# A change to a kernel

A Trainium2 kernel in raw Bass. Each change is traced through the code before it is run; then its result is given, and at the end why.

## The inputs

From the reference program:

~~~python
D_MODEL = 1024
BATCH = 1
SEQ = 256
DEPTH = 2
PLE_DIM = 256
ROPE_THETA = 500000.0
NORM_EPS = 1e-6
Q_BLOCK = 128
DA_HEADS = 4
DA_DQK = 64
DA_DV = 2 * DA_DQK
DA_ROT = DA_DQK // 4
SSD_HEADS = 8
SSD_HEADDIM = 64
SSD_DINNER = SSD_HEADS * SSD_HEADDIM
SSD_GROUPS = 2
SSD_DSTATE = 128
SSD_CONV = 4
SSD_CHUNK = 128
SSD_CONV_DIM = SSD_DINNER + 2 * SSD_GROUPS * SSD_DSTATE
GLA_HEADS = 4
GLA_DK = 64
GLA_DV = 128
GLA_GATE_RANK = 16
GLA_GATE_NORMALIZER = 16.0
GLA_CHUNK = 64
DA_WIDTH = DA_HEADS * DA_DV
GLA_WIDTH = GLA_HEADS * GLA_DV
MIX_WIDTH = DA_WIDTH + SSD_DINNER + GLA_WIDTH
D_FF = -(-8 * D_MODEL // (3 * 256)) * 256
IN_SIZES = (
    DA_HEADS * 2 * DA_DQK,
    DA_HEADS * 2 * DA_DQK,
    DA_WIDTH,
    SSD_DINNER,
    SSD_CONV_DIM,
    SSD_HEADS,
    GLA_HEADS * GLA_DK,
    GLA_HEADS * GLA_DK,
    GLA_WIDTH,
    GLA_WIDTH,
    GLA_GATE_RANK,
)
IN_COLS = sum(IN_SIZES)
IN_SPLITS = tuple(int(v) for v in np.cumsum(IN_SIZES)[:-1])
DEPTH_2 = 1
def setup_inputs(seed=0):
    out = dict(first_inputs(seed))
    for name, value in second_inputs(seed + 1).items():
        if name != "x":
            out[name + "_2"] = value
    return out
def setup_inputs(seed=0):
    import zlib
    import numpy as np
    out = dict(_drawn_inputs(seed))
    spreads = {}
    factors = {'da_q_norm': 3.383,
     'da_k_norm': 4.221,
     'da_lambda_q1': 2.843,
     'da_sub_norm': 3.709,
     'ssd_norm': 2.718,
     'gla_b_gate': 5.251,
     'gla_norm': 3.696,
     'norm1_g_2': 3.499,
     'hg_lower_bounds_2': 3.283,
     'hg_norm_g_2': 5.91,
     'conv_b_2': 3.985,
     'lru_b_r_2': 8.0,
     'lru_b_i_2': 7.051,
     'norm2_g_2': 3.295,
     'b_group_2': 4.441,
     'b_router_2': 5.323,
     'final_g_2': 2.818}
    for name, (base, spread) in spreads.items():
        noise = np.random.default_rng([zlib.crc32(name.encode()), seed]).standard_normal(out[name].shape)
        drawn = base * np.exp(spread * noise) if base else spread * noise
        out[name] = __import__('jax').numpy.asarray(drawn.astype(out[name].dtype))
    for name, factor in factors.items():
        out[name] = (out[name] * factor).astype(out[name].dtype)
    return out
~~~

## The kernel

This version passes the check below. Parts that the changes do not touch are left out, as marked.

~~~python
import math
from contextlib import ExitStack
import concourse.bass as bass
from concourse import mybir
import numpy as np
F32 = mybir.dt.float32
I32 = mybir.dt.int32
ACT = mybir.ActivationFunctionType
ALU = mybir.AluOpType
AX = mybir.AxisListType
P = 128
D = 1024
KD = D // P
SEQ = 256
NT = SEQ // P
DEPTH = 2
EPS = 1e-6
SLOT = 4096
NB = 3
NPS = 8
DA_H, DQK, DV, ROT = 4, 64, 128, 16
ROPE_THETA = 500000.0
SSD_H, SSD_P, SSD_N, SSD_G, CONV = 8, 64, 128, 2, 4
GLA_H, GLA_DK, GLA_DV, GLA_C, GLA_RANK = 4, 64, 128, 64, 16
D_FF = 2816
KF = D_FF // P
MIX = 1536
KM = MIX // P
COL = dict(q=0, k=512, v=1024, z=1536, xbc=2048, dt=3072, gq=3080, gk=3336, gv=3592, gg=4104, lr=4616)
NM = 16
NTOK = NM + SEQ
HG_H = 4
LB = 8
NG, EPG = 4, 8
NE = NG * EPG
DE = 512
KE = DE // P
SL = 64
PAIRS = NE // 2
MAX_PASSES = SEQ // SL
LEVELS = [64, 32, 16, 8, 4, 2, 1]
LAYER_TILES = [
    ("n1", 4), ("q", 2), ("k", 2), ("lr", 1), ("dt", 1), ("xbc", 4), ("qkT", 4), ("v", 2), ("sc", 8), ("gqk", 2), ("xbT", 3),
    ("z", 2), ("at", 3), ("pv", 2), ("cumc", 1), ("cumb", 4), ("cb", 1), ("gv", 2), ("gk", 1), ("gg", 2), ("yd", 2), ("st", 1),
    ("yo", 1), ("keT", 1), ("gst", 3), ("gat", 2), ("go", 2),
    ("mixT", 6), ("wo", 4), ("n2", 4), ("ffn", KF), ("dn", 4), ("n3", 4), ("pT", 1), ("pg", 4), ("pp", 4),
]
N_LEVELS = len(LEVELS) + 1
UNITS = 12
UNITS_AFTER = [[0, 1], [2, 3], [4, 5], [6, 7], [8], [9], [10], [11]]
SECOND_TILES = (
    [("m1", 4), ("mm", 1), ("hf", 4), ("hq", 2), ("hi", 3), ("hog", 2), ("lx", 8), ("hkm", 1), ("hk0", 1), ("hsm", 1), ("hs0", 1)]
    + [tile for i in range(N_LEVELS) for tile in [(("lev", i), 2)] + [(("unit", u), 1) for u in UNITS_AFTER[i]]]
    + [("ho", 2), ("oaT", 2), ("lr_r", 8), ("lr_i", 8), ("ua", 4), ("ub", 4), ("wo2", 4), ("m2", 4), ("rt", 1), ("rk", 1)]
)
def number_tiles():
    first, n = {}, 0
    for name, count in [("cp", 2)]:
        first[name] = n
        n += count
    for layer in range(DEPTH):
        for name, count in LAYER_TILES:
            first[name, layer] = n
            n += count
    for name, count in SECOND_TILES:
        first[name] = n
        n += count
    return first, n
TILE, N_TILES = number_tiles()
ROWS1 = 58
# ... lines 71 to 77 left out
def lambda_init(layer):
    return 0.8 - 0.6 * math.exp(-0.3 * layer)
def first_loads(d, layer):
    w = d["w_in"][layer].rearrange("(k p) n -> p k n", p=P)
    T = lambda name: TILE[name, layer]
    out = []
    def cols(c0, n, tile):
        out.append(([(0, KD, n, w[:, :, c0:c0 + n])], ("full", tile)))
    cols(COL["q"], 512, T("q") + 1)
    cols(COL["k"], 512, T("k") + 1)
    out.append(([(0, KD, 16, w[:, :, COL["lr"]:COL["lr"] + 16]), (KD * 16, KD, 8, w[:, :, COL["dt"]:COL["dt"] + 8])],
                ("full", T("dt"))))
    cols(COL["xbc"], 512, T("xbc") + 1)
    cols(COL["xbc"] + 512, 512, T("xbc") + 3)
# ... lines 92 to 99 left out
    for f in range(KF // 2):
        out.append(([(0, KD, 256, g[:, :, 256 * f:256 * f + 256]), (2048, KD, 256, u[:, :, 256 * f:256 * f + 256])],
                    ("full", T("ffn") + 2 * f + 1)))
    rows(out, d["w_ffn_down"][layer], KF, T("dn") + 3)
    rows(out, d["ple_w_gate"][layer], KD, T("pg") + 3)
    rows(out, d["ple_w_proj"][layer], 2, T("pp") + 3)
    return out
def rows(out, w, k_chunks, last_tile):
    v = w.rearrange("(k p) n -> p k n", p=P)
    for k in range(0, k_chunks, 4):
        n = min(4, k_chunks - k)
        out.append(([(0, n, D, v[:, k:k + n, :])], ("full", last_tile) if k + n == k_chunks else ("used",)))
def second_loads(d):
    w = d["w_in_2"][0].rearrange("(k p) n -> p k n", p=P)
    out = []
    for c0, tile in ((512, TILE["hf"] + 3), (0, TILE["hq"] + 1), (1024, TILE["hi"] + 2), (1536, TILE["hog"] + 1),
                     (2048, TILE["lx"] + 3), (2560, TILE["lx"] + 7), *[(3072 + 512 * i, TILE["unit", 2 * i + 1]) for i in range(UNITS // 2)]):
        out.append(([(0, KD, 512, w[:, :, c0:c0 + 512])], ("full", tile)))
    r = [(0, LB, P, d["lru_w_r_2"][0].rearrange("n i j -> i n j")), (1024, LB, P, d["lru_w_i_2"][0].rearrange("n i j -> i n j"))]
    out.append((r, ("full", TILE["lr_i"] + 7)))
    rows(out, d["w_up_a_2"][0], 4, TILE["ua"] + 3)
    v = d["w_up_b_2"][0].rearrange("(k p) n -> p k n", p=P)
    out.append(([(0, 4, D, v[:, 0:4, :])], ("full", TILE["ub"] + 3)))
    out.append(([(0, 4, D, v[:, 4:8, :])], ("full", TILE["ub"] + 3)))
    rows(out, d["w_out_2"][0], KD, TILE["wo2"] + 3)
    return out
def program(nc, d, out):
    LOADS = first_loads(d, 0) + first_loads(d, 1) + second_loads(d)
    n, freed = 0, []
    for _, by in LOADS:
        if by[0] == "used":
            n += 1
            freed.append(("used", n))
        else:
            freed.append(by)
    N_LOADS = len(LOADS)
    full_at, filled = [], [0] * NB
    for c, (parts, _) in enumerate(LOADS):
        filled[c % NB] += 16 * len(parts)
        full_at.append(filled[c % NB])
    with ExitStack() as ctx:
        def sb(name, shape, dt=F32):
            return ctx.enter_context(nc.sbuf_tensor(name, shape, dt))
        sems = {}
        def sem(name):
            if name not in sems:
                sems[name] = ctx.enter_context(nc.semaphore(name))
            return sems[name]
        ring = sb("weights", [P, NB, SLOT])
        h = sb("h", [P, NT, D])
        hmeta = sb("h_meta", [P, D])
        xT = sb("xT", [P, KM, NTOK])
        xn = sb("xn", [P, NT, D])
        mix = sb("mix", [P, NT, MIX])
# ... lines 154 to 164 left out
        neg = sb("neg", [P, P])
        lev = sb("lev", [P, 8, P])
        xi = sb("xi", [P, P], I32)
        xs_ = sb("xs_", [P, P], I32)
# ... lines 169 to 183 left out
        arena = sb("arena", [P, 22400])
        psum = [ctx.enter_context(nc.psum_tensor(f"bank{i}", [P, 512], F32)) for i in range(NPS)]
        class Carve:
            def __init__(self, at):
                self.at = at
            def take(self, *shape):
                n = int(np.prod(shape))
                v = arena[:, self.at:self.at + n]
                self.at += n
                assert self.at <= 22400, self.at
                if len(shape) == 2:
                    v = v.rearrange("p (a b) -> p a b", a=shape[0])
                elif len(shape) == 3:
                    v = v.rearrange("p (a b c) -> p a b c", a=shape[0], b=shape[1])
                elif len(shape) == 4:
                    v = v.rearrange("p (a b c e) -> p a b c e", a=shape[0], b=shape[1], c=shape[2])
                return v
# ... lines 201 to 236 left out
        lx = c.take(KD, NTOK + CONV - 1)
# ... lines 238 to 241 left out
        R = c.at
# ... lines 243 to 246 left out
        G = c.take(HG_H, SEQ)
        ke0 = c.take(HG_H, P)
        acc = c.take(NT, HG_H, P)
        S = c.take(2, HG_H, P)
# ... lines 251 to 257 left out
        wlev = mflat[:, 0:1024].rearrange("p (a b) -> p a b", a=HG_H)
        qlev = mflat[:, 1024:2048].rearrange("p (a b) -> p a b", a=HG_H)
        klev = mflat[:, 2048:3072].rearrange("p (a b) -> p a b", a=HG_H)
        oaT = mflat[:, 0:1024].rearrange("p (a b) -> p a b", a=4)
# ... lines 262 to 277 left out
        def bc1v(layer, name):
            o, n = BC1[name]
            return bc[:, layer * NBC1 + o:layer * NBC1 + o + n]
        def bc2v(name):
            o, n = BC2[name]
            return bc[:, o:o + n]
        def slot(ch, k, n, off=0):
            return ring[:, ch % NB, off:off + k * n].rearrange("p (k n) -> p k n", k=k)
        class Counts:
            def __init__(self):
                self.seen = {}
            def next(self, name, by=1):
                self.seen[name] = self.seen.get(name, 0) + by
                return self.seen[name]
        def psum_full(tile):
            return sem(f"psum_full{tile % NPS}")
        def psum_free(tile):
            return sem(f"psum_free{tile % NPS}")
        def fills(tile):
            return tile // NPS + 1
        def chunk_full(ch):
            return sem(f"chunk_full{ch % NB}")
        block = ctx.enter_context(nc.Block())
        def pair_full(b):
            return sem(f"pair_full{b}")
        def pair_free(b):
            return sem(f"pair_free{b}")
        @block.sync
        def _(sp):
            sp.dma_start(h[:, :, :], d["x"][0].rearrange("(t p) n -> p t n", p=P)).then_inc(sem("x_loaded"), 16)
            for ch, (parts, _) in enumerate(LOADS):
# ... lines 309 to 314 left out
                for off, k, nn, src in parts:
                    sp.dma_start(slot(ch, k, nn, off), src).then_inc(sem(f"chunk_full{ch % NB}"), 16)
            wg = d["w_gate_2"][0].rearrange("e (k p) n -> e p k n", p=P)
            wu = d["w_up_2"][0].rearrange("e (k p) n -> e p k n", p=P)
            wd = d["w_down_2"][0].rearrange("e (k p) n -> e p k n", p=P)
            wsrc = [(wg, 0, KD), (wu, 0, KD), (wg, 1, KD), (wu, 1, KD), (wd, 0, KE), (wd, 1, KE)]
            def expert_load(pair, c6):
                src, odd, k = wsrc[c6]
                if isinstance(pair, int):
                    v = src[2 * pair + odd]
                else:
                    v = src[bass.ds(pair * 2 + odd, 1)].rearrange("e p k n -> (e p) k n")
                sp.dma_start(expert_slot[c6].rearrange("p (k n) -> p k n", k=k), v).then_inc(sem(f"expert_chunk{c6}"), 16)
            def pair_loads(n, pair):
                sp.wait_ge(pair_full(3), n)
                expert_load(pair, 0)
                expert_load(pair, 1)
                sp.wait_ge(pair_full(0), n * 2)
                expert_load(pair, 2)
                expert_load(pair, 3)
                sp.wait_ge(sem("down0_used"), n)
                expert_load(pair, 4)
                sp.wait_ge(pair_full(2), n * 2)
                expert_load(pair, 5)
# ... lines 339 to 360 left out
        def _(g):
# ... lines 362 to 385 left out
            def rsqrt(cols):
                g.wait_ge(sem("power_asked"), n.next("power_asked"))
                g.tensor_tensor(st2[:, 0:cols], st1[:, 0:cols], mhalf[:, 0:cols], ALU.pow).then_inc(sem("power_done"), 1)
# ... lines 389 to 408 left out
            g.dma_start(bc2v("brt"), d["b_router_2"][0].rearrange("g e -> (g e)").partition_broadcast(P)).then_inc(sem("late_rows_loaded"), 16)
            g.memset(lx[:, :, 0:CONV - 1], 0.0).then_inc(sem("zeros"), 1)
            rsqrt(3)
            for i in range(len(LEVELS)):
                g.wait_ge(sem("w_ready"), n.next("w_ready"))
                if i:
                    g.wait_ge(psum_full(TILE["lev", i - 1] + 1), fills(TILE["lev", i - 1] + 1))
                else:
                    g.wait_ge(sem("h_norm"), n.next("h_norm"))
                g.tensor_tensor(klev, kT[:, :, NM:NTOK], wlev, ALU.mult).then_inc(sem("klev_ready"), 1)
            rsqrt(8)
            rsqrt(2)
# ... lines 421 to 424 left out
        def _(pe):
            n = Counts()
            mm = nc.tensor.matmul
            def claim(tile):
                if tile >= NPS:
                    pe.wait_ge(psum_free(tile - NPS), fills(tile - NPS))
                return psum[tile % NPS]
            def tokens_out(tile, ch, t0=NM):
                pe.wait_ge(chunk_full(ch), full_at[ch])
                w = slot(ch, KD, 512)
                for t in range(NT):
                    b = claim(tile + t)
                    for k in range(KD):
                        ins = mm(b[:, :], xT[:, k, t0 + P * t:t0 + P * t + P], w[:, k, :], start=(k == 0), stop=(k == KD - 1))
                    ins.then_inc(psum_full(tile + t), 1)
            def channels_out(tile, ch, n0, nt, per):
                pe.wait_ge(chunk_full(ch), full_at[ch])
                w = slot(ch, KD, 512)
                for m in range(4):
                    b = claim(tile + m // per)
                    o = (m % per) * nt
                    for k in range(KD):
                        ins = mm(b[:, o:o + nt], w[:, k, P * m:P * m + P], xT[:, k, n0:n0 + nt], start=(k == 0), stop=(k == KD - 1))
                    if m % per == per - 1:
                        ins.then_inc(psum_full(tile + m // per), 1)
            def transposes(tile, src, cols, q=P):
                b = claim(tile)
                for j, at in enumerate(cols):
                    ins = nc.tensor.transpose(b[:, q * j:q * j + q], src[0:q, at:at + P], ident[0:q, 0:q])
                ins.then_inc(psum_full(tile), 1)
            def norm_turns(tile, src):
                for t in range(NT):
                    for half in range(2):
                        transposes(tile + 2 * t + half, src[:, t, :], [512 * half + P * j for j in range(4)])
            def rows_out(tile, ch, k_chunks, lhs, mark):
                banks = [claim(tile + i) for i in range(4)]
                for k in range(k_chunks):
                    if k % 4 == 0:
                        pe.wait_ge(chunk_full(ch), full_at[ch])
                    kn = min(4, k_chunks - (k - k % 4))
                    w = slot(ch, kn, D)
# ... lines 466 to 482 left out
            for layer in range(DEPTH):
                T = lambda name: TILE[name, layer]
# ... lines 485 to 489 left out
                tokens_out(T("k"), ch + 1)
                pe.wait_ge(chunk_full(ch + 2), full_at[ch + 2])
                b = claim(T("lr"))
                w = slot(ch + 2, KD, 16)
# ... lines 494 to 640 left out
                for f in range(KF):
                    if f % 2 == 0:
                        pe.wait_ge(chunk_full(ch + f // 2), full_at[ch + f // 2])
                    b = claim(T("ffn") + f)
                    for q in range(2):
# ... lines 646 to 673 left out
            for i in range(5):
                pe.wait_ge(psum_free(TILE["m1"] + i), fills(TILE["m1"] + i))
            channels_out(TILE["hf"], ch, 0, NTOK, 1)
            channels_out(TILE["hq"], ch + 1, NM, SEQ, 2)
            tokens_out(TILE["hi"], ch + 2)
            b = claim(TILE["hi"] + 2)
            w = slot(ch + 2, KD, 512)
            for k in range(KD):
                ins = mm(b[0:NM, :], xT[:, k, 0:NM], w[:, k, :], start=(k == 0), stop=(k == KD - 1))
            ins.then_inc(psum_full(TILE["hi"] + 2), 1)
            tokens_out(TILE["hog"], ch + 3)
            channels_out(TILE["lx"], ch + 4, 0, NTOK, 1)
            channels_out(TILE["lx"] + 4, ch + 5, 0, NTOK, 1)
            pe.wait_ge(sem("ke_ready"), n.next("ke_ready"))
            b = claim(TILE["hkm"])
# ... lines 689 to 694 left out
            ins.then_inc(psum_full(TILE["hk0"]), 1)
            pe.wait_ge(psum_free(TILE["hkm"]), fills(TILE["hkm"]))
            pe.wait_ge(psum_free(TILE["hk0"]), fills(TILE["hk0"]))
            b = claim(TILE["hsm"])
            kem = wlev[0:NM, :, 0:P]
            for hh in range(HG_H):
                ins = mm(b[:, P * hh:P * hh + P], kem[:, hh, :], vt[0:NM, 2, P * hh:P * hh + P], start=True, stop=True)
            ins.then_inc(psum_full(TILE["hsm"]), 1)
            b = claim(TILE["hs0"])
            for hh in range(HG_H):
                ins = mm(b[:, P * hh:P * hh + P], ke0[:, hh, :], vt[:, 0, P * hh:P * hh + P], start=True, stop=True)
            ins.then_inc(psum_full(TILE["hs0"]), 1)
            for i in range(N_LEVELS):
                if i < len(LEVELS):
                    pe.wait_ge(sem("klev_ready"), n.next("klev_ready"))
                    pe.wait_ge(sem("qlev_ready"), n.next("qlev_ready"))
                    ka, qa = klev, qlev
                else:
                    ka, qa = kT[:, :, NM:NTOK], qT
                for t in range(NT):
                    tile = TILE["lev", i] + t
                    b = claim(tile)
                    for hh in range(HG_H):
                        ins = mm(b[:, P * hh:P * hh + P], ka[:, hh, P * t:P * t + P], qa[:, hh, P * t:P * t + P], start=True, stop=True)
                    ins.then_inc(psum_full(tile), 1)
                for u in UNITS_AFTER[i]:
                    uc = ch + 6 + u // 2
                    pe.wait_ge(chunk_full(uc), full_at[uc])
                    b = claim(TILE["unit", u])
                    for m in range(2):
                        for k in range(KD):
                            ins = mm(b[:, 256 * m:256 * m + 256], slot(uc, KD, 512)[:, k, P * (2 * (u % 2) + m):P * (2 * (u % 2) + m) + P],
                                     xT[:, k, NM:NTOK], start=(k == 0), stop=(k == KD - 1))
                    ins.then_inc(psum_full(TILE["unit", u]), 1)
            ch += 12
            pe.wait_ge(sem("inter_ready"), n.next("inter_ready"))
            for t in range(NT):
                b = claim(TILE["ho"] + t)
                for hh in range(HG_H):
                    mm(b[:, P * hh:P * hh + P], qlev[:, hh, P * t:P * t + P], S[:, t, hh, :], start=True, stop=False)
                    ins = mm(b[:, P * hh:P * hh + P], acc[:, t, hh, :], vt[:, t, P * hh:P * hh + P], start=False, stop=True)
                ins.then_inc(psum_full(TILE["ho"] + t), 1)
            pe.wait_ge(sem("oa_ready"), n.next("oa_ready"))
            for t in range(NT):
                transposes(TILE["oaT"] + t, oa[:, t, :], [P * j for j in range(4)])
            pe.wait_ge(sem("xc_ready"), n.next("xc_ready"))
            pe.wait_ge(chunk_full(ch), full_at[ch])
            for i, name in enumerate(("lr_r", "lr_i")):
                w = slot(ch, LB, P, 1024 * i)
                for m in range(LB):
                    b = claim(TILE[name] + m)
                    mm(b[:, 0:NTOK], w[:, m, :], xc[:, m, :], start=True, stop=True).then_inc(psum_full(TILE[name] + m), 1)
            ch += 1
            for i in range(2):
                pe.wait_ge(psum_free(TILE["oaT"] + i), fills(TILE["oaT"] + i))
            pe.wait_ge(chunk_full(ch), full_at[ch])
            for m in range(KD):
                b = claim(TILE["ua"] + m // 2)
                o = 256 * (m % 2)
                for k in range(4):
                    ins = mm(b[:, o:o + 256], slot(ch, 4, D)[:, k, P * m:P * m + P], oaT[:, k, :], start=(k == 0), stop=(k == 3))
                if m % 2:
                    ins.then_inc(psum_full(TILE["ua"] + m // 2), 1)
            pe.wait_ge(sem("lru_ready"), n.next("lru_ready"))
            pe.wait_ge(chunk_full(ch + 1), full_at[ch + 1])
            pe.wait_ge(chunk_full(ch + 2), full_at[ch + 2])
            for m in range(KD):
                b = claim(TILE["ub"] + m // 2)
                o = 256 * (m % 2)
                for k in range(KD):
                    ins = mm(b[:, o:o + 256], slot(ch + 1 + k // 4, 4, D)[:, k % 4, P * m:P * m + P], th[:, k, NM:NTOK], start=(k == 0), stop=(k == KD - 1))
                if m % 2:
                    ins.then_inc(psum_full(TILE["ub"] + m // 2), 1)
            ch += 3
            pe.wait_ge(sem("merged_ready"), n.next("merged_ready"))
            ch = rows_out(TILE["wo2"], ch, KD, lambda k, t: mTt[:, k, P * t:P * t + P], True)
            pe.wait_ge(sem("xn_ready"), n.next("xn_ready"))
            norm_turns(TILE["m2"], xn)
            for i in range(4):
                pe.wait_ge(psum_free(TILE["m2"] + i), fills(TILE["m2"] + i))
            pe.wait_ge(sem("route_weights_loaded"), 16 * 6)
            pe.wait_ge(sem("late_rows_loaded"), 16 * 5)
            b = claim(TILE["rt"])
            for t in range(NT):
                for k in range(KD):
                    ins = mm(b[:, 64 * t:64 * t + NG + NE], xT[:, k, NM + P * t:NM + P * t + P], wrt[:, k, :], start=(k == 0), stop=(k == KD - 1))
            ins.then_inc(psum_full(TILE["rt"]), 1)
            assert ch == N_LOADS, (ch, N_LOADS)
            pe.wait_ge(sem("chosen_ready"), n.next("chosen_ready"))
            b = claim(TILE["rk"])
            mm(b[:, 0:NE], tri[:, :], chosen[:, 0, :], start=True, stop=True)
            mm(b[:, NE:2 * NE], tri[:, :], chosen[:, 1, :], start=True, stop=False)
            mm(b[:, NE:2 * NE], ones[:, :], chosen[:, 0, :], start=False, stop=True)
            mm(b[:, 2 * NE:3 * NE], ones[:, :], chosen[:, 0, :], start=True, stop=False)
            mm(b[:, 2 * NE:3 * NE], ones[:, :], chosen[:, 1, :], start=False, stop=True).then_inc(psum_full(TILE["rk"]), 1)
            for i in range(NPS):
                pe.wait_ge(psum_free(N_TILES - NPS + i), fills(N_TILES - NPS + i))
            def sum_up(start=False):
                for q in range(4):
                    t, half = divmod(q, 2)
                    ins = mm(psum[4 + q][:, :], pickT[:, P * t:P * t + P], yE[:, 512 * half:512 * half + 512],
                             start=start, stop=True, skip_group_check=True)
                return ins
            def pair(n):
                pe.wait_ge(sem("pick_ready"), n + 1)
# ... lines 800 to 852 left out
        def _(act):
            n = Counts()
            def copy(dst, tile, src, func=ACT.Copy, **kw):
                act.wait_ge(psum_full(tile), fills(tile))
                act.activation(dst, src, func, **kw).then_inc(psum_free(tile), 1)
# ... lines 858 to 887 left out
            for layer in range(DEPTH):
                T = lambda name: TILE[name, layer]
                def tokens(name, col, func=ACT.Copy):
                    for t in range(NT):
                        copy(tm[:, t, col:col + 512], T(name) + t, psum[(T(name) + t) % NPS][:, :], func)
# ... lines 893 to 909 left out
                act.wait_ge(sem("act_step"), n.next("act_step"))
                act.activation(s8[:, 6:8, 0:8], s8[:, 6:8, 0:8], ACT.Exp, scale=-1.0).then_inc(sem("act_step"), 1)
                act.wait_ge(sem("act_step"), n.next("act_step"))
                act.activation(s8[:, 6:8, 0:8], s8[:, 6:8, 0:8], ACT.Ln, bias=1.0).then_inc(sem("softplus_ln"), 1)
                act.activation(s8[:, 8, 0:8], bc1v(layer, "alog"), ACT.Exp).then_inc(sem("softplus_ln"), 1)
                act.wait_ge(sem("lam_dots"), n.next("lam_dots"))
                act.activation(s8[:, 4, 0:2], s8[:, 5, 0:2], ACT.Exp).then_inc(sem("lam_exp"), 1)
                tokens("v", 1024)
                for t in range(NT):
                    act.wait_ge(sem("scores_ready"), n.next("scores_ready"))
                    act.activation(sc[t], sc[t], ACT.Exp).then_inc(sem("exp_done"), 1)
                for i in range(2):
                    b = psum[(T("gqk") + i) % NPS]
                    copy(gqk[:, 2 * i:2 * i + 2, :], T("gqk") + i, b[:, :].rearrange("p (m t) -> p m t", m=2))
                tokens("z", 1536, ACT.Silu)
                act.wait_ge(sem("cum_ready"), n.next("cum_ready"))
                act.activation(s8[:, 13:15, 0:16], s8[:, 11:13, 0:16], ACT.Exp).then_inc(sem("cum_exp"), 1)
                for t in range(NT):
                    act.wait_ge(sem("seg_ready"), n.next("seg_ready"))
                    act.activation(decay[:, t], decay[:, t], ACT.Exp).then_inc(sem("decay_exp"), 1)
                tokens("gv", 2048)
                act.wait_ge(sem("gate_ready"), n.next("gate_ready"))
                act.activation(gtmp, gcum, ACT.Abs).then_inc(sem("act_step"), 1)
                act.wait_ge(sem("act_step"), n.next("act_step"))
                act.activation(gtmp, gtmp, ACT.Exp, scale=-1.0).then_inc(sem("act_step"), 1)
                act.wait_ge(sem("act_step"), n.next("act_step"))
                act.activation(gtmp, gtmp, ACT.Ln, bias=1.0).then_inc(sem("gate_ln"), 1)
# ... lines 937 to 940 left out
                act.activation(enb, gcum, ACT.Exp, scale=-1.0)
                act.activation(ke, gtmp, ACT.Exp).then_inc(sem("gla_exp"), 1)
                for t in range(NT):
                    for q in range(3):
# ... lines 945 to 953 left out
                for t in range(NT):
                    for half in range(2):
                        tile = T("n3") + 2 * t + half
                        copy(xT[:, 4 * half:4 * half + 4, NM + P * t:NM + P * t + P], tile,
                             psum[tile % NPS][:, :].rearrange("p (j t) -> p j t", j=4))
                copy(pT.rearrange("p a b -> p (a b)"), T("pT"), psum[T("pT") % NPS][:, :])
# ... lines 960 to 963 left out
            for m in range(4):
                copy(fT[:, m, :], TILE["hf"] + m, psum[(TILE["hf"] + m) % NPS][:, 0:NTOK])
            act.wait_ge(psum_free(TILE["hf"] + 3), fills(TILE["hf"] + 3))
            act.activation(kT, fT, ACT.Sigmoid, scale=-1.0).then_inc(sem("act_step"), 1)
# ... lines 968 to 980 left out
            act.wait_ge(sem("gend_ready"), n.next("gend_ready"))
            act.activation(fT[:, :, 0:NM], fT[:, :, 0:NM], ACT.Exp)
            act.activation(klev[:, :, 0:P], klev[:, :, 0:P], ACT.Exp).then_inc(sem("gend_exp"), 1)
            for m in range(KD):
                copy(lx[:, m, CONV - 1:], TILE["lx"] + m, psum[(TILE["lx"] + m) % NPS][:, 0:NTOK])
            copy(wlev[0:NM, :, 0:P], TILE["hkm"], psum[TILE["hkm"] % NPS][0:NM, :].rearrange("p (h d) -> p h d", h=4))
            copy(ke0, TILE["hk0"], psum[TILE["hk0"] % NPS][:, :].rearrange("p (h d) -> p h d", h=4))
            def copy_unit(u):
                dst, func = ((ly, ACT.Copy), (ga, ACT.Sigmoid), (gb, ACT.Sigmoid))[u // 4]
                copy(dst[:, 2 * (u % 4):2 * (u % 4) + 2, :], TILE["unit", u],
                     psum[TILE["unit", u] % NPS][:, :].rearrange("p (m t) -> p m t", m=2), func)
            for i in range(N_LEVELS):
                if i < len(LEVELS):
                    act.wait_ge(sem("diff_ready"), n.next("diff_ready"))
                    act.activation(wlev, wlev, ACT.Abs).then_inc(sem("act_step"), 1)
                    act.wait_ge(sem("act_step"), n.next("act_step"))
                    act.activation(wlev, wlev, ACT.Exp, scale=-1.0).then_inc(sem("w_ready"), 1)
                for u in UNITS_AFTER[i - 1] if i else ():
                    copy_unit(u)
            for u in UNITS_AFTER[-1]:
                copy_unit(u)
            act.wait_ge(sem("qexp_asked"), n.next("qexp_asked"))
            act.activation(wlev, G, ACT.Exp).then_inc(sem("qexp_done"), 1)
            act.wait_ge(sem("xc_ready"), n.next("xc_ready"))
            for name, dst, o in (("lr_r", ra, CP2["br"]), ("lr_i", iu, CP2["bi"])):
                for m in range(LB):
                    copy(dst[:, m, :], TILE[name] + m, psum[(TILE[name] + m) % NPS][:, 0:NTOK], ACT.Sigmoid, bias=cp2[:, o + m:o + m + 1])
            act.wait_ge(sem("lam_ready"), n.next("lam_ready"))
            act.activation(s8[:, 20, 0:8], cp2[:, 72:80], ACT.Abs).then_inc(sem("act_step"), 1)
            act.wait_ge(sem("act_step"), n.next("act_step"))
            act.activation(s8[:, 20, 0:8], s8[:, 20, 0:8], ACT.Exp, scale=-1.0).then_inc(sem("act_step"), 1)
            act.wait_ge(sem("act_step"), n.next("act_step"))
            act.activation(s8[:, 20, 0:8], s8[:, 20, 0:8], ACT.Ln, bias=1.0).then_inc(sem("lam_ln"), 1)
            act.wait_ge(sem("loga_ready"), n.next("loga_ready"))
            act.activation(th, ra, ACT.Tanh, scale=-1.0).then_inc(sem("act_step"), 1)
            act.wait_ge(sem("act_step"), n.next("act_step"))
            act.activation(ra, ra, ACT.Exp).then_inc(sem("a_ready"), 1)
            act.wait_ge(sem("gelu_asked"), n.next("gelu_asked"))
            act.activation(iu[:, :, NM:], iu[:, :, NM:], ACT.Tanh, scale=math.sqrt(2 / math.pi)).then_inc(sem("gelu_tanh"), 1)
            act.wait_ge(sem("sq_ready"), n.next("sq_ready"))
            act.activation(th, th, ACT.Sqrt).then_inc(sem("sq_done"), 1)
            act.wait_ge(sem("route_exp_asked"), n.next("route_exp_asked"))
            act.activation(s8[:, 2:4, 0:NG], s8[:, 2:4, 0:NG], ACT.Exp)
            act.activation(s8[:, 4, 0:2], s8[:, 4, 0:2], ACT.Exp).then_inc(sem("route_exp"), 1)
            act.wait_ge(sem("passes_ready"), 1)
            n_passes = act.value_load(passes[0:1, 0:1], min_val=1, max_val=MAX_PASSES)
            with act.Fori(0, n_passes) as turn:
                with act.Fori(0, PAIRS) as i:
                    n_ = turn * PAIRS + i
                    act.wait_ge(pair_full(1), n_ * 2 + 1)
                    act.activation(xsE[:, 4:8, :], psum[1][:, :].rearrange("p (k n) -> p k n", k=4), ACT.Copy).then_inc(pair_free(1), 1)
                    act.wait_ge(pair_full(3), n_ + 1)
                    act.activation(silE[:, 0, :], psum[3][:, 0:KE * SL], ACT.Silu).then_inc(sem("expert_silu"), 1)
                    act.wait_ge(pair_full(0), n_ * 2 + 2)
# ... lines 1035 to 1040 left out
        def _(v):
            n = Counts()
            TT, TS, STT = nc.vector.tensor_tensor, nc.vector.tensor_scalar, nc.vector.scalar_tensor_tensor
            def bank(tile):
                return psum[tile % NPS]
            def rsqrt(cols, width):
                TS(st1[:, 0:cols], st1[:, 0:cols], 1.0 / width, EPS, ALU.mult, ALU.add).then_inc(sem("power_asked"), 1)
                v.wait_ge(sem("power_done"), n.next("power_done"))
# ... lines 1049 to 1074 left out
            def norm_evac(tile, gain):
                for t in range(NT):
                    for half in range(2):
                        k = tile + 2 * t + half
                        v.wait_ge(psum_full(k), fills(k))
                        src = bank(k)[:, :].rearrange("p (j t) -> p j t", j=4)
                        dst = xT[:, 4 * half:4 * half + 4, NM + P * t:NM + P * t + P]
                        if gain is None:
                            nc.vector.tensor_copy(dst, src).then_inc(psum_free(k), 1)
                        else:
                            TT(dst, src, gain[:, 4 * half:4 * half + 4].unsqueeze(2).to_broadcast([P, 4, P]), ALU.mult).then_inc(psum_free(k), 1)
            def add_rows(tile):
                for i in range(4):
                    k = tile + i
                    dst = h[:, i // 2, 512 * (i % 2):512 * (i % 2) + 512]
                    v.wait_ge(psum_full(k), fills(k))
                    TT(dst, dst, bank(k)[:, :], ALU.add).then_inc(psum_free(k), 1)
                    v.wait_ge(psum_free(k), fills(k))
# ... lines 1093 to 1095 left out
            for layer in range(DEPTH):
                T = lambda name: TILE[name, layer]
# ... lines 1098 to 1100 left out
                if layer == 0:
# ... lines 1102 to 1109 left out
                    for i, b in enumerate(LEVELS):
                        TS(lev[:, i, :], xf[:, :], float(b), None, ALU.is_ge).then_inc(sem("dve_step"), 1)
                        v.wait_ge(sem("dve_step"), n.next("dve_step"))
                        STT(lev[:, i, :], xf[:, :], float(2 * b), lev[:, i, :], ALU.is_lt, ALU.mult).then_inc(sem("dve_step"), 1)
                        v.wait_ge(sem("dve_step"), n.next("dve_step"))
                    nc.vector.tensor_copy(lev[:, 7, :], ident[:, :]).then_inc(sem("dve_step"), 1)
                    v.wait_ge(sem("dve_step"), n.next("dve_step"))
                    v.wait_ge(sem("bc_loaded"), 16 * 27)
# ... lines 1118 to 1462 left out
            v.wait_ge(sem("dve_step"), n.next("dve_step"))
            TT(fT, fT, s8[:, 17, 0:4].unsqueeze(2).to_broadcast([P, 4, NTOK]), ALU.add).then_inc(sem("f_ready"), 1)
            v.wait_ge(sem("f_ready"), n.next("f_ready"))
            v.wait_ge(sem("f_ln"), n.next("f_ln"))
# ... lines 1467 to 1493 left out
            def level_diff(i):
                b2 = 2 * LEVELS[i]
                gv = g2.rearrange("p (n b) -> p n b", b=b2)
                TT(w2.rearrange("p (n b) -> p n b", b=b2), gv,
                          gv[:, :, b2 // 2 - 1:b2 // 2].to_broadcast([P, 1024 // b2, b2]), ALU.subtract).then_inc(sem("diff_ready"), 1)
                v.wait_ge(sem("diff_ready"), n.next("diff_ready"))
            level_diff(0)
            for i in range(len(LEVELS) + 1):
                if i < len(LEVELS):
                    v.wait_ge(sem("w_ready"), i + 1)
                    TT(qlev, qT, wlev, ALU.mult).then_inc(sem("qlev_ready"), 1)
                    v.wait_ge(sem("qlev_ready"), n.next("qlev_ready"))
                    v.wait_ge(sem("klev_ready"), i + 1)
# ... lines 1507 to 1522 left out
            v.sem_inc(sem("qexp_asked"), 1)
            v.wait_ge(sem("qexp_done"), n.next("qexp_done"))
            for hh in range(HG_H):
                STT(S[:, 1, hh, :], S[:, 0, hh, :], wlev[:, hh, P - 1:P], S[:, 1, hh, :], ALU.mult, ALU.add).then_inc(sem("dve_step"), 1)
                v.wait_ge(sem("dve_step"), n.next("dve_step"))
            TT(qlev, qT, wlev, ALU.mult).then_inc(sem("inter_ready"), 1)
            v.wait_ge(sem("inter_ready"), n.next("inter_ready"))
            for t in range(NT):
                k = TILE["ho"] + t
                v.wait_ge(psum_full(k), fills(k))
                nc.vector.tensor_copy(oa[:, t, :], bank(k)[:, :]).then_inc(psum_free(k), 1)
# ... lines 1534 to 1550 left out
            for t in range(NT):
                k = TILE["oaT"] + t
                v.wait_ge(psum_full(k), fills(k))
                nc.vector.tensor_copy(oaT[:, :, P * t:P * t + P], bank(k)[:, :].rearrange("p (j t) -> p j t", j=4)).then_inc(psum_free(k), 1)
            v.wait_ge(sem("zeros"), n.next("zeros"))
            for m in range(KD):
                TS(xc[:, m, :], lx[:, m, 0:NTOK], cp2[:, 16 + m:17 + m], cp2[:, 48 + m:49 + m], ALU.mult, ALU.add).then_inc(sem("dve_step"), 1)
                v.wait_ge(sem("dve_step"), n.next("dve_step"))
                for j in range(1, CONV):
                    STT(xc[:, m, :], lx[:, m, j:j + NTOK], cp2[:, 16 + 8 * j + m:17 + 8 * j + m], xc[:, m, :], ALU.mult, ALU.add).then_inc(sem("dve_step"), 1)
                    v.wait_ge(sem("dve_step"), n.next("dve_step"))
            v.sem_inc(sem("xc_ready"), 1)
# ... lines 1563 to 1565 left out
            lam8 = s8[:, 21, 0:8]
            TS(lam8, cp2[:, 72:80], -1.0, 0.0, ALU.mult, ALU.max).then_inc(sem("dve_step"), 1)
            v.wait_ge(sem("dve_step"), n.next("dve_step"))
            TT(lam8, lam8, s8[:, 20, 0:8], ALU.add).then_inc(sem("dve_step"), 1)
            v.wait_ge(sem("dve_step"), n.next("dve_step"))
            TS(lam8, lam8, -8.0, None, ALU.mult).then_inc(sem("dve_step"), 1)
            v.wait_ge(sem("dve_step"), n.next("dve_step"))
            TT(ra, ra, lam8.unsqueeze(2).to_broadcast([P, 8, NTOK]), ALU.mult).then_inc(sem("loga_ready"), 1)
            v.wait_ge(sem("loga_ready"), n.next("loga_ready"))
            TT(xc, xc, iu, ALU.mult).then_inc(sem("dve_step"), 1)
            v.wait_ge(sem("dve_step"), n.next("dve_step"))
            v.wait_ge(sem("a_ready"), n.next("a_ready"))
            iux = iu[:, :, NM:]
            TT(iux, ly, ly, ALU.mult).then_inc(sem("dve_step"), 1)
            v.wait_ge(sem("dve_step"), n.next("dve_step"))
            TS(iux, iux, 0.044715, 1.0, ALU.mult, ALU.add).then_inc(sem("dve_step"), 1)
            v.wait_ge(sem("dve_step"), n.next("dve_step"))
            TT(iux, iux, ly, ALU.mult).then_inc(sem("gelu_asked"), 1)
            v.wait_ge(sem("gelu_asked"), n.next("gelu_asked"))
            v.wait_ge(sem("gelu_tanh"), n.next("gelu_tanh"))
            STT(ly, iux, 1.0, ly, ALU.add, ALU.mult).then_inc(sem("dve_step"), 1)
            v.wait_ge(sem("dve_step"), n.next("dve_step"))
            TT(iu, ra, ra, ALU.mult).then_inc(sem("dve_step"), 1)
            v.wait_ge(sem("dve_step"), n.next("dve_step"))
            STT(th, iu, 1.0, th, ALU.add, ALU.mult).then_inc(sem("sq_ready"), 1)
            v.wait_ge(sem("sq_ready"), n.next("sq_ready"))
            v.wait_ge(sem("sq_done"), n.next("sq_done"))
            TT(xc, xc, th, ALU.mult).then_inc(sem("dve_step"), 1)
            v.wait_ge(sem("dve_step"), n.next("dve_step"))
            for m in range(KD):
                nc.vector.tensor_tensor_scan(th[:, m, :], ra[:, m, :], xc[:, m, :], 0.0, ALU.mult, ALU.add).then_inc(sem("dve_step"), 1)
                v.wait_ge(sem("dve_step"), n.next("dve_step"))
            STT(th[:, :, NM:], th[:, :, NM:], 0.5, ly, ALU.mult, ALU.mult).then_inc(sem("lru_ready"), 1)
            v.wait_ge(sem("lru_ready"), n.next("lru_ready"))
            for i in range(4):
                k = TILE["ua"] + i
                v.wait_ge(psum_full(k), fills(k))
                TT(ga[:, 2 * i:2 * i + 2, :], ga[:, 2 * i:2 * i + 2, :], bank(k)[:, :].rearrange("p (m t) -> p m t", m=2), ALU.mult).then_inc(psum_free(k), 1)
                v.wait_ge(psum_free(k), fills(k))
            for i in range(4):
                k = TILE["ub"] + i
                v.wait_ge(psum_full(k), fills(k))
                TT(gb[:, 2 * i:2 * i + 2, :], gb[:, 2 * i:2 * i + 2, :], bank(k)[:, :].rearrange("p (m t) -> p m t", m=2), ALU.mult).then_inc(psum_free(k), 1)
                v.wait_ge(psum_free(k), fills(k))
            TT(mTt, ga, gb, ALU.add).then_inc(sem("merged_ready"), 1)
            v.wait_ge(sem("merged_ready"), n.next("merged_ready"))
            add_rows(TILE["wo2"])
            norm_rows(gain_row=bc2v("n2"))
            norm_evac(TILE["m2"], None)
            k = TILE["rt"]
            v.wait_ge(psum_full(k), fills(k))
            lg = mflat[:, 0:72].rearrange("p (t e) -> p t e", t=2)
            bias = bc[:, 2560:2596].unsqueeze(1).to_broadcast([P, NT, NG + NE])
            TT(lg, bank(k)[:, 0:P].rearrange("p (t e) -> p t e", t=2)[:, :, 0:NG + NE], bias, ALU.add).then_inc(psum_free(k), 1)
            v.wait_ge(psum_free(k), fills(k))
# ... lines 1621 to 1626 left out
            def first_max(val, w, mx, hot, at):
                b3 = [P, NT, w]
                nc.vector.reduce_max(mx, val, axis=AX.X).then_inc(sem("dve_step"), 1)
                v.wait_ge(sem("dve_step"), n.next("dve_step"))
                TT(hot, val, mx.unsqueeze(2).to_broadcast(b3), ALU.is_equal).then_inc(sem("dve_step"), 1)
                v.wait_ge(sem("dve_step"), n.next("dve_step"))
                TT(hot, hot, iof[:, 0:w].unsqueeze(1).to_broadcast(b3), ALU.mult).then_inc(sem("dve_step"), 1)
                v.wait_ge(sem("dve_step"), n.next("dve_step"))
                nc.vector.tensor_reduce(at, hot, AX.X, ALU.min).then_inc(sem("dve_step"), 1)
                v.wait_ge(sem("dve_step"), n.next("dve_step"))
                TT(hot, iof[:, 0:w].unsqueeze(1).to_broadcast(b3), at.unsqueeze(2).to_broadcast(b3), ALU.is_equal).then_inc(sem("dve_step"), 1)
                v.wait_ge(sem("dve_step"), n.next("dve_step"))
# ... lines 1639 to 1652 left out
            m1, a1, h1 = s8[:, 5, 4:6], s8[:, 5, 6:8], s8[:, 13:15, 0:8]
            m2, a2, h2 = s8[:, 5, 8:10], s8[:, 5, 10:12], s8[:, 16:18, 0:8]
            first_max(sel, EPG, m1, h1, a1)
            STT(sel, h1, -3e38, sel, ALU.mult, ALU.add).then_inc(sem("dve_step"), 1)
            v.wait_ge(sem("dve_step"), n.next("dve_step"))
            first_max(sel, EPG, m2, h2, a2)
            TT(s8[:, 4, 0:2], m2, m1, ALU.subtract).then_inc(sem("route_exp_asked"), 1)
            v.wait_ge(sem("route_exp_asked"), n.next("route_exp_asked"))
            hs = s8[:, 19:21, 0:8]
# ... lines 1662 to 1734 left out
_INS = ['x', 'p', 'positions', 'attn_norm', 'w_in', 'da_q_norm', 'da_k_norm', 'da_lambda_q1', 'da_lambda_k1',
# ... lines 1736 to 1741 left out
def kernel(**inputs):
# ... lines 1743 to 1748 left out
    for name in _INS:
        a = _np.ascontiguousarray(inputs[name])
        arrays[f"in_{name}"] = a
        d[name] = nc.dram_tensor(f"in_{name}", a.shape, _mybir.dt.from_np(a.dtype), kind="ExternalInput").ap()
    out = nc.dram_tensor("out_0", (1, SEQ, D), _mybir.dt.float32, kind="ExternalOutput").ap()
# ... lines 1754 to 1757 left out
~~~

## The check

Each version is built for the chip and then run in the instruction-level simulator with its race detector on. The run must end, and the outputs must be finite and agree with the reference within bounds. A version can fail by a data race, a semaphore race, a deadlock, NaN or inf, wrong values, a read of memory that it has not written, or a refusal by the build. The simulator fills memory that was never written with NaN and refuses most reads of bytes that still belong to an earlier tile.

## Change 1, to the kernel above

~~~diff
--- before.py
+++ after.py
@@ -47,11 +47,15 @@
 ]
 N_LEVELS = len(LEVELS) + 1
 UNITS = 12
-UNITS_AFTER = [[0, 1], [2, 3], [4, 5], [6, 7], [8], [9], [10], [11]]
+UNITS_AFTER = [[0], [], [1], [], [2], [], [3], [4]]
+UNITS_NORM, UNITS_CONV, UNITS_LRU = [5, 6], [7, 8, 9], [10, 11]
+def unit_tiles(units):
+    return [(("unit", u), 1) for u in units]
 SECOND_TILES = (
     [("m1", 4), ("mm", 1), ("hf", 4), ("hq", 2), ("hi", 3), ("hog", 2), ("lx", 8), ("hkm", 1), ("hk0", 1), ("hsm", 1), ("hs0", 1)]
-    + [tile for i in range(N_LEVELS) for tile in [(("lev", i), 2)] + [(("unit", u), 1) for u in UNITS_AFTER[i]]]
-    + [("ho", 2), ("oaT", 2), ("lr_r", 8), ("lr_i", 8), ("ua", 4), ("ub", 4), ("wo2", 4), ("m2", 4), ("rt", 1), ("rk", 1)]
+    + [tile for i in range(N_LEVELS) for tile in [(("lev", i), 2)] + unit_tiles(UNITS_AFTER[i])]
+    + [("ho", 2)] + unit_tiles(UNITS_NORM) + [("oaT", 2)] + unit_tiles(UNITS_CONV) + [("lr_r", 8), ("lr_i", 8), ("ua", 4)]
+    + unit_tiles(UNITS_LRU) + [("ub", 4), ("wo2", 4), ("m2", 4), ("rt", 1), ("rk", 1)]
 )
 def number_tiles():
     first, n = {}, 0
@@ -113,11 +117,12 @@
     w = d["w_in_2"][0].rearrange("(k p) n -> p k n", p=P)
     out = []
     for c0, tile in ((512, TILE["hf"] + 3), (0, TILE["hq"] + 1), (1024, TILE["hi"] + 2), (1536, TILE["hog"] + 1),
-                     (2048, TILE["lx"] + 3), (2560, TILE["lx"] + 7), *[(3072 + 512 * i, TILE["unit", 2 * i + 1]) for i in range(UNITS // 2)]):
+                     (2048, TILE["lx"] + 3), (2560, TILE["lx"] + 7), *[(3072 + 512 * i, TILE["unit", 2 * i + 1]) for i in range(UNITS // 2 - 1)]):
         out.append(([(0, KD, 512, w[:, :, c0:c0 + 512])], ("full", tile)))
     r = [(0, LB, P, d["lru_w_r_2"][0].rearrange("n i j -> i n j")), (1024, LB, P, d["lru_w_i_2"][0].rearrange("n i j -> i n j"))]
     out.append((r, ("full", TILE["lr_i"] + 7)))
     rows(out, d["w_up_a_2"][0], 4, TILE["ua"] + 3)
+    out.append(([(0, KD, 512, w[:, :, 5632:6144])], ("full", TILE["unit", UNITS - 1])))
     v = d["w_up_b_2"][0].rearrange("(k p) n -> p k n", p=P)
     out.append(([(0, 4, D, v[:, 0:4, :])], ("full", TILE["ub"] + 3)))
     out.append(([(0, 4, D, v[:, 4:8, :])], ("full", TILE["ub"] + 3)))
@@ -704,6 +709,19 @@
             for hh in range(HG_H):
                 ins = mm(b[:, P * hh:P * hh + P], ke0[:, hh, :], vt[:, 0, P * hh:P * hh + P], start=True, stop=True)
             ins.then_inc(psum_full(TILE["hs0"]), 1)
+            unit_chunk = {u: ch + 6 + u // 2 for u in range(UNITS - 2)}
+            unit_chunk.update({u: ch + 6 + UNITS // 2 - 1 + 2 for u in UNITS_LRU})
+            ch += 6 + UNITS // 2 - 1
+            def units_out(units):
+                for u in units:
+                    uc = unit_chunk[u]
+                    pe.wait_ge(chunk_full(uc), full_at[uc])
+                    b = claim(TILE["unit", u])
+                    for m in range(2):
+                        for k in range(KD):
+                            ins = mm(b[:, 256 * m:256 * m + 256], slot(uc, KD, 512)[:, k, P * (2 * (u % 2) + m):P * (2 * (u % 2) + m) + P],
+                                     xT[:, k, NM:NTOK], start=(k == 0), stop=(k == KD - 1))
+                    ins.then_inc(psum_full(TILE["unit", u]), 1)
             for i in range(N_LEVELS):
                 if i < len(LEVELS):
                     pe.wait_ge(sem("klev_ready"), n.next("klev_ready"))
@@ -717,16 +735,7 @@
                     for hh in range(HG_H):
                         ins = mm(b[:, P * hh:P * hh + P], ka[:, hh, P * t:P * t + P], qa[:, hh, P * t:P * t + P], start=True, stop=True)
                     ins.then_inc(psum_full(tile), 1)
-                for u in UNITS_AFTER[i]:
-                    uc = ch + 6 + u // 2
-                    pe.wait_ge(chunk_full(uc), full_at[uc])
-                    b = claim(TILE["unit", u])
-                    for m in range(2):
-                        for k in range(KD):
-                            ins = mm(b[:, 256 * m:256 * m + 256], slot(uc, KD, 512)[:, k, P * (2 * (u % 2) + m):P * (2 * (u % 2) + m) + P],
-                                     xT[:, k, NM:NTOK], start=(k == 0), stop=(k == KD - 1))
-                    ins.then_inc(psum_full(TILE["unit", u]), 1)
-            ch += 12
+                units_out(UNITS_AFTER[i])
             pe.wait_ge(sem("inter_ready"), n.next("inter_ready"))
             for t in range(NT):
                 b = claim(TILE["ho"] + t)
@@ -734,9 +743,11 @@
                     mm(b[:, P * hh:P * hh + P], qlev[:, hh, P * t:P * t + P], S[:, t, hh, :], start=True, stop=False)
                     ins = mm(b[:, P * hh:P * hh + P], acc[:, t, hh, :], vt[:, t, P * hh:P * hh + P], start=False, stop=True)
                 ins.then_inc(psum_full(TILE["ho"] + t), 1)
+            units_out(UNITS_NORM)
             pe.wait_ge(sem("oa_ready"), n.next("oa_ready"))
             for t in range(NT):
                 transposes(TILE["oaT"] + t, oa[:, t, :], [P * j for j in range(4)])
+            units_out(UNITS_CONV)
             pe.wait_ge(sem("xc_ready"), n.next("xc_ready"))
             pe.wait_ge(chunk_full(ch), full_at[ch])
             for i, name in enumerate(("lr_r", "lr_i")):
@@ -755,6 +766,8 @@
                     ins = mm(b[:, o:o + 256], slot(ch, 4, D)[:, k, P * m:P * m + P], oaT[:, k, :], start=(k == 0), stop=(k == 3))
                 if m % 2:
                     ins.then_inc(psum_full(TILE["ua"] + m // 2), 1)
+            ch += 1
+            units_out(UNITS_LRU)
             pe.wait_ge(sem("lru_ready"), n.next("lru_ready"))
             pe.wait_ge(chunk_full(ch + 1), full_at[ch + 1])
             pe.wait_ge(chunk_full(ch + 2), full_at[ch + 2])
@@ -997,10 +1010,11 @@
                     act.activation(wlev, wlev, ACT.Exp, scale=-1.0).then_inc(sem("w_ready"), 1)
                 for u in UNITS_AFTER[i - 1] if i else ():
                     copy_unit(u)
-            for u in UNITS_AFTER[-1]:
+            for u in UNITS_AFTER[-1] + UNITS_NORM + UNITS_CONV:
+                if u == UNITS_NORM[0]:
+                    act.wait_ge(sem("qexp_asked"), n.next("qexp_asked"))
+                    act.activation(wlev, G, ACT.Exp).then_inc(sem("qexp_done"), 1)
                 copy_unit(u)
-            act.wait_ge(sem("qexp_asked"), n.next("qexp_asked"))
-            act.activation(wlev, G, ACT.Exp).then_inc(sem("qexp_done"), 1)
             act.wait_ge(sem("xc_ready"), n.next("xc_ready"))
             for name, dst, o in (("lr_r", ra, CP2["br"]), ("lr_i", iu, CP2["bi"])):
                 for m in range(LB):
@@ -1019,6 +1033,8 @@
             act.activation(iu[:, :, NM:], iu[:, :, NM:], ACT.Tanh, scale=math.sqrt(2 / math.pi)).then_inc(sem("gelu_tanh"), 1)
             act.wait_ge(sem("sq_ready"), n.next("sq_ready"))
             act.activation(th, th, ACT.Sqrt).then_inc(sem("sq_done"), 1)
+            for u in UNITS_LRU:
+                copy_unit(u)
             act.wait_ge(sem("route_exp_asked"), n.next("route_exp_asked"))
             act.activation(s8[:, 2:4, 0:NG], s8[:, 2:4, 0:NG], ACT.Exp)
             act.activation(s8[:, 4, 0:2], s8[:, 4, 0:2], ACT.Exp).then_inc(sem("route_exp"), 1)
~~~

### Trace

1. The diff in order.
- Tile table: `UNITS_AFTER` shrinks to units 0 to 4; units 5,6 come after `ho`, 7,8,9 after `oaT`, 10,11 after `ua`. This moves banks (tile % 8).
- `second_loads`: five unit chunks stay in place; the chunk of columns 5632:6144 moves behind the `ua` rows (ring slots, `chunk_full`).
- PE: `units_out` with `unit_chunk`, new steps of `ch`, and three new call places.
- ACT: units 5 to 9 are copied after the `qexp` activation; units 10 and 11 after `sq_done`.
- No DVE, Pool or SP line changes.

2. Do chunk numbers still match the loads? Let c be `ch` at `hf`. Loads: c to c+5 are hf, hq, hi, hog, lx, lx; c+6 to c+10 are units 0 to 9; c+11 is `lr`; c+12 is `ua`; c+13 is units 10/11; c+14 and c+15 are `ub`; then `wo2`. On PE, `unit_chunk` gives c+6 for unit 0, c+10 for unit 9, and c+6+5+2 = c+13 for 10 and 11. `ch += 6 + UNITS // 2 - 1` gives c+11, read by `lr`; the existing `ch += 1` gives c+12 for `ua`; the new one gives c+13, so `ch + 1` and `ch + 2` are the two `ub` chunks, and `ch += 3` lands on `wo2` at c+16. The load count is unchanged. Numbers agree.

3. Can the ring stall? SP's wait lines are left out; the release entries name a full tile or a used count. With NB = 3, load c+10 replaces c+7 (unit 3), c+11 replaces c+8 (unit 5), c+12 replaces c+9 (unit 7), c+13 replaces c+10 (unit 9), c+14 replaces c+11 (lr_i+7). Each releasing tile is earlier in PE's order than the first use of the new chunk. No cycle appears in that order.

4. PSUM claims, with lev 0 at offset 0: lev0 0,1; u0 2; lev1 3,4; lev2 5,6; u1 7; lev3 8,9; lev4 10,11; u2 12; lev5 13,14; lev6 15,16; u3 17; lev7 18,19; u4 20; ho 21,22; u5 23; u6 24; oaT 25,26; u7 to u9 27 to 29; lr_r 30 to 37. Tile 10 needs tile 2 freed: ACT copies u0 at i=1. Tile 15 needs 7 (u1), copied at i=3. Tile 20 needs 12 (u2), copied at i=5. Tile 25 needs 17 (u3), copied at i=7. Tile 28 needs 20 (u4), copied before `qexp`. Tile 29 needs 21, freed by DVE's `oa` copy. PE matches this order, since `units_out` is called exactly where the table lists the tiles.

5. Could moving `qexp` hang ACT against PE? ACT copies u4 first; PE issues u4 after lev7, with no need of `inter_ready`. ACT then waits `qexp_asked`, sent by DVE after its level loop, and writes `wlev`; DVE then gives `inter_ready`, PE makes `ho`, then u5 and u6. ACT's copies of 5 and 6 follow. `oa_ready` comes from DVE (part of those lines is left out), then u7 to u9, copied before ACT's `xc_ready` wait. No loop: none of those units waits on something ACT does after them.

6. The late pair: with `ua` at U, units 10 and 11 are U+4 and U+5, `ub` is U+6 to U+9, `wo2` is U+10 to U+13. Unit 10 claims after lr_i+4, unit 11 after lr_i+5; ACT frees both long before `sq_done`. `ub` claims lr_i+6, lr_i+7, ua, ua+1. The last two are freed by DVE after `lru_ready`; DVE there waits only for `ua` full, which PE has already signalled. So no deadlock at this point.

7. Who reads the moved destinations? `copy_unit` maps u//4: units 0 to 3 go to `ly`, 4 to 7 to `ga`, 8 to 11 to `gb`; unit 8 writes `gb[:, 0:2, :]`, 9 `gb[:, 2:4, :]`, 10 `gb[:, 4:6, :]`, 11 `gb[:, 6:8, :]`. DVE reads `ly` after `a_ready`, which ACT raises after all copies of 0 to 9. ACT is strict FIFO per the Trainium skill's TensorE page, and PE's `lr` claims also waited for the frees of units 5 to 9. So `ly`, `ga` and `gb[:, 0:4, :]` are written before DVE touches them.

8. Does the same hold for `gb[:, 4:8, :]`? ACT issues `act.activation(th, th, ACT.Sqrt).then_inc(sem("sq_done"), 1)` and only then `copy_unit(10)` and `copy_unit(11)`. Those copies' only increment is `psum_free` of the banks of U+4 and U+5. DVE passes `sq_done`, which precedes the copies, then multiplies, scans eight times, raises `lru_ready`, and handles `ua`. At `ub`, i=2, it waits `psum_full(k)` for U+8 and runs `TT(gb[:, 2 * i:2 * i + 2, :], gb[...], bank(k)...)` on `gb[:, 4:6, :]`, reading and writing it.

9. Could that `psum_full` carry the ACT copy indirectly? PE reaches U+8 after `lru_ready` (DVE), chunks c+14 and c+15 (SP), and claims on lr_i+6, lr_i+7 and ua. SP's two `ub` loads are released by lr_i+7 and ua+3 full, from PE. None includes the frees of U+4 or U+5. DVE's own `psum_free` waits concern U to U+3 and U+6 to U+9, whose residues mod 8 relative to U are 0 to 3, 6, 7, 0, 1; never 4 or 5. The first wait on U+4's free is PE's claim for wo2+2 (U+12), and PE issues `rows_out` only after `merged_ready`, which DVE raises after its `gb` reads. ACT's next named signal is `route_exp`, later still. The whole DVE stretch between `sq_done` and `merged_ready` is printed, and it has no such wait.

10. Is the old order what closed this? In the earlier tile table units 10 and 11 preceded `ho`, so ACT copied them ahead of `a_ready` and `sq_done`, and claims of later tiles waited on their frees. The move removed both orderings. The engines are unsynchronised except through semaphores, as the Trainium skill's overview states, so the ACT write of `gb[:, 4:6, :]` and the DVE read-write have no order.

11. Other moved reads: the late units read `xT[:, k, NM:NTOK]`; the printed next writer, `norm_evac(TILE["m2"], None)`, follows PE work that is later in its stream. Some buffer aliases are in left-out lines and stay open.

12. Forecast: chunk, bank and wait counts are consistent, so the run should reach the merge. In practice the ACT copies have eight scans and the `ub` matmuls as slack, so values may well be right, but nothing orders the accesses to `gb[:, 4:8, :]`; the race detector should report ACT against DVE there. That is present on every schedule and ranks first.

Verdict before the run: it fails with a data race (chance of passing: 4 in 100).

### Result

The version failed with a data race.

~~~text
RaceCondition: Single-core race (core 0)
READ(arena) without proper synchronization with prior op WRITE(arena) which is Activation instruction #280, but this READ is only synchronized with Activation instructions through #279.
Prior Instruction I-4425 : ACT Activation wait:S[psum_full0]>=40 out=[dt.float32@arena_set+7320:[[22400, 128], [1, 512]]] in=[dt.float32@bank0_set:[[512, 128], [1, 512]], 0, 1, 0] func=ActivationFunctionType.Sigmoid  update:S[psum_free0]++1
Current Instruction I-6110 : DVE TensorTensor wait:S[psum_full4]>=40 out=[dt.float32@arena_set+7320:[[22400, 128], [1, 512]]] in=[dt.float32@arena_set+7320:[[22400, 128], [1, 512]], dt.float32@bank4_set:[[512, 128], [1, 512]]] op=AluOpType.mult  update:S[psum_free4]++1
~~~

## Trying a fix

Step 8 found this. The ACT Sigmoid on `psum_full0` at 40 is unit 10's copy, U+4; the DVE multiply on `psum_full4` at 40 is `ub` i=2, U+8, both on arena+7320, `gb[:, 4:6, :]`. Unit 11 and i=3 need the same wait.

~~~diff
--- before.py
+++ after.py
@@ -1620,4 +1620,7 @@
                 v.wait_ge(psum_free(k), fills(k))
             for i in range(4):
+                if 8 + i in UNITS_LRU:
+                    late = TILE["unit", 8 + i]
+                    v.wait_ge(psum_free(late), fills(late))
                 k = TILE["ub"] + i
                 v.wait_ge(psum_full(k), fills(k))
~~~

The waits at i=2 and i=3 count the increments carried by the copies of units 10 and 11. PE issues both units before its `lru_ready` wait, so no cycle forms. The next frees of those banks, wo2+2 and wo2+3, come from DVE after these waits, so no semaphore race is added. Left-out aliases and an error in a later stretch that never ran remain the small risk. Chance of passing: 92 in 100.

The patched version passed the check.

The run confirms that the patched version passes every check in the simulator; it was not run on a chip. The patch cures the fault: each wait counts the increment raised by the late copy itself, and the whole move of the units is kept. It gives up only the freedom of DVE's last two `gb` multiplies to start before those copies end. Neither wait was tested alone.

## Why change 1 failed

The deciding rule is the one in the Trainium skill's overview: engines run in parallel, and only semaphores order them. Before the change, units 10 and 11 were copied ahead of `a_ready` and `sq_done` on ACT, so DVE's waits on those signals covered the copies too. A chip is exposed as well, though the scans and `ub` matmuls leave slack, so wrong values there are possible, not certain (not run).

The trace in hindsight. Steps 8 and 9 decided it, and both hold: the copies come after `sq_done`, and no wait on DVE's path to the `gb` multiply covers their frees.

The patched version ran to the end, which settles the deadlock questions of steps 3, 5 and 6 for the simulator. Step 3 rested on SP's left-out wait lines and step 5 partly on left-out `oa_ready` lines. Step 11 left aliases open, and the check reported none as a race. That the values may well be right, as step 12 has it, stays a guess, since the failing version stopped at the race.

To carry over. When a PSUM copy is moved later on its engine, past the semaphore that its reader last waits on, check that the reader waits on something that the copy itself raises or that is ordered after it; a filled bank of another tile shows it only where the matmuls that filled it were themselves ordered after the copy, for example by a claim that waited on the copy's free.
